# A change to a kernel

A Trainium2 kernel in raw Bass for eight cores. Each change is traced through the code before it is run; then its result is given, and at the end why.

## The inputs

From the reference program:

~~~python
D_MODEL = 1024
BATCH = 8
SEQ = 4096
DEPTH = 2
N_MIXERS = 2
D_FF = 2816
CONV_WIDTH = 31
ATTN_GROUPS = ((128, 1), (512, 4), (2048, 16))
N_GROUPS = len(ATTN_GROUPS)
HEADS_PER_GROUP = 8
HEAD_DIM = 128
QKV_COLS = N_GROUPS * 3 * HEADS_PER_GROUP * HEAD_DIM
ATTN_OUT = HEADS_PER_GROUP * HEAD_DIM
ATTN_BLOCK = 128
NORM_EPS = 1e-6
N_CONV_LAYERS = (DEPTH + N_MIXERS - 1) // N_MIXERS
N_ATTN_LAYERS = DEPTH // N_MIXERS
kernel_name = "hybrid_conformer_conv_dilated_attn_macaron"
def setup_inputs(seed: int = 0) -> dict:
    key = jax.random.key(seed)
    ks = jax.random.split(key, 16)
    nrm = lambda k, shape, scale: jax.random.normal(k, shape, jnp.float32) * scale
    return {
        "x": nrm(ks[0], (BATCH, SEQ, D_MODEL), 1.0),
        "norm_g": 1.0 + nrm(ks[1], (DEPTH, 3, D_MODEL), 0.02),
        "ffn_w_in": nrm(ks[2], (DEPTH, 2, D_MODEL, 2 * D_FF), D_MODEL ** -0.5),
        "ffn_w_out": nrm(ks[3], (DEPTH, 2, D_FF, D_MODEL), D_FF ** -0.5),
        "conv_w_pw1": nrm(ks[4], (N_CONV_LAYERS, D_MODEL, 2 * D_MODEL), D_MODEL ** -0.5),
        "conv_b_pw1": nrm(ks[5], (N_CONV_LAYERS, 2 * D_MODEL), 0.01),
        "conv_w_dw": nrm(ks[6], (N_CONV_LAYERS, CONV_WIDTH, D_MODEL), CONV_WIDTH ** -0.5),
        "conv_b_dw": nrm(ks[7], (N_CONV_LAYERS, D_MODEL), 0.01),
        "conv_norm_g": 1.0 + nrm(ks[8], (N_CONV_LAYERS, D_MODEL), 0.02),
        "conv_w_pw2": nrm(ks[9], (N_CONV_LAYERS, D_MODEL, D_MODEL), D_MODEL ** -0.5),
        "conv_b_pw2": nrm(ks[10], (N_CONV_LAYERS, D_MODEL), 0.01),
        "attn_w_qkv": nrm(ks[11], (N_ATTN_LAYERS, D_MODEL, QKV_COLS), D_MODEL ** -0.5),
        "attn_q_norm": 1.0 + nrm(ks[12], (N_ATTN_LAYERS, N_GROUPS, HEAD_DIM), 0.02),
        "attn_k_norm": 1.0 + nrm(ks[13], (N_ATTN_LAYERS, N_GROUPS, HEAD_DIM), 0.02),
        "attn_w_o": nrm(ks[14], (N_ATTN_LAYERS, ATTN_OUT, D_MODEL), ATTN_OUT ** -0.5),
    }
~~~

## The kernel

This version passes the check below. Parts that the changes do not touch are left out, as marked.

~~~python
import contextlib
import numpy as np
import concourse.bass as bass
import concourse.mybir as mybir
from concourse.bass_utils import run_bass_kernel_spmd
F32 = mybir.dt.float32
BF16 = mybir.dt.bfloat16
AF = mybir.ActivationFunctionType
ALU = mybir.AluOpType
P = 128
D = 1024
DC = 8
FF = 2816
FC = 22
T = 512
S = 4096
NT = S // T
NP = NT // 2
NHEAD = 8
# ... lines 20 to 22 left out
SH = 9
TW = SH * P
UH = 8
UW = UH + 256
# ... lines 27 to 38 left out
RING6 = (0, 1, 2, 3, 4, 5)
# ... lines 40 to 51 left out
class Kern:
# ... lines 53 to 59 left out
        self.at = {}
        self.sg_keys = []
        self.build()
    def sem(self, name):
        return self.nc.alloc_semaphore(name=name)
    def dram_in(self, name, shape, dt=F32):
        return self.nc.dram_tensor(name, list(shape), dt, kind="ExternalInput").ap()
# ... lines 67 to 134 left out
    def take(self, key, banks, frees=1):
        before = []
# ... lines 137 to 143 left out
        self.at[key] = (lead, self.nfull[lead], self.nfree[lead])
        return before
    def ring(self, ring, n=1):
        i = self.pos.get(ring, 0)
        self.pos[ring] = i + n
        return [ring[(i + j) % len(ring)] for j in range(n)]
    def full(self, key):
        b, f, r = self.at[key]
        return self.bank_full[b], f
    def free(self, key):
        b, f, r = self.at[key]
        return self.bank_free[b], r
    def bank(self, key):
        return self.ps[:, self.at[key][0], :]
    def claim(self, e, key, banks, frees=1):
        for k in self.take(key, banks, frees):
            e.wait_ge(*self.free(k))
        return self.ps[:, banks[0], :]
# ... lines 162 to 182 left out
    def slot_free(self, e, kind, k):
        r = RA if kind == "A" else RB
        if k >= r:
            e.wait_ge(*self.full(self.at[kind, k - r]))
# ... lines 187 to 195 left out
    def sp_fill(self, e, m):
        kind, k, idx = self.seq[m]
        r = RA if kind == "A" else RB
        if m < self.ncast:
            src = self.d_wa[idx] if kind == "A" else self.d_wb[idx]
            for i, c0, w in self.parts_of[m]:
                if i >= RS:
                    e.wait_ge(self.s_cast, i - RS + 1)
                e.dma_start(out=self.stage[i % RS][:, 0:w], in_=src[:, c0:c0 + w]).then_inc(self.s_st[i % RS], 16)
# ... lines 205 to 229 left out
    def sp_late_load(self, e, n):
# ... lines 231 to 238 left out
        src = self.d_wa[idx] if kind == "A" else self.d_wb[idx]
        e.dma_start(out=self.stage[i][:, 0:w], in_=src[:, c0:c0 + w]).then_inc(self.s_late_in[i], 16)
# ... lines 241 to 259 left out
    def build(self):
        nc = self.nc
        self.d_x = self.dram_in("x", [NT, P, DC * T])
        d_cols = self.dram_in("cols", [P, 144])
# ... lines 264 to 268 left out
        self.d_out = nc.dram_tensor("out", [NT, P, DC * T], F32, kind="ExternalOutput").ap()
        self.wA = nc.dram_tensor("wA", [NA, P, 2048], BF16).ap()
        self.wB = nc.dram_tensor("wB", [NB, P, FF], BF16).ap()
        self.xs = nc.dram_tensor("xs", [NT, P, DC * T], F32).ap()
        self.qk_s = nc.dram_tensor("qk_s", [3, NHEAD, 2, P, S], BF16).ap()
        self.v_s = nc.dram_tensor("v_s", [3, NHEAD, P, S], BF16).ap()
# ... lines 275 to 281 stand in the diff
        self.s_slot = {"A": [self.sem(f"slotA_loaded{i}") for i in range(RA)],
                       "B": [self.sem(f"slotB_loaded{i}") for i in range(RB)]}
        self.s_cst = {"A": [self.sem(f"cast_storedA{i}") for i in range(RA)],
                      "B": [self.sem(f"cast_storedB{i}") for i in range(RB)]}
# ... lines 286 to 300 left out
        self.s_xs = [self.sem(f"xs_stored{i}") for i in range(2)]
        self.s_tmade = self.sem("table_made")
        self.s_tst = [self.sem(f"table_stored{i}") for i in range(2)]
        self.s_dg = [self.sem(f"table_loaded{i}") for i in range(RD)]
# ... lines 305 to 313 stand in the diff
        self.s_zs = self.sem("conv_silu")
        self.s_v = [[self.sem(f"v_read{s}_{k}") for k in range(4)] for s in range(2)]
        self.s_sqh = self.sem("qk_square")
        self.s_r2 = self.sem("qk_rstd")
        self.s_qst = [self.sem(f"qk_stored{i}") for i in range(RQ)]
        self.s_vst = [self.sem(f"v_stored{i}") for i in range(2)]
        with contextlib.ExitStack() as top:
            sb = lambda name, shape, dt: top.enter_context(nc.sbuf_tensor(name, list(shape), dt))
            self.ps = top.enter_context(nc.psum_tensor("ps", [P, 8, 512], F32))
            self.ident_b = sb("ident_b", [P, P], BF16)
            self.onesd_b = sb("onesd_b", [P, P], BF16)
            self.ones_b = sb("ones_b", [P, P], BF16)
            self.cols = sb("cols_t", [P, 144], F32)
# ... lines 327 to 330 left out
            self.g32 = self.cols[:, 0:48].rearrange("p (d g) -> p d g", g=6)
            self.bcol = self.cols[:, 48:72].rearrange("p (d g) -> p d g", g=3)
            self.cvb = self.cols[:, 72:104]
            self.cvg = self.cols[:, 104:136]
            self.qkcol = self.cols[:, 136:142]
            with contextlib.ExitStack() as es:
                sb1 = lambda name, shape, dt: es.enter_context(nc.sbuf_tensor(name, list(shape), dt))
                self.setup(sb1("sqf", [P, 2 * P + 32], F32), d_cols, d_sq)
            with contextlib.ExitStack() as es:
                sbp = lambda name, shape, dt: es.enter_context(nc.sbuf_tensor("p1_" + name, list(shape), dt))
# ... lines 341 to 368 left out
    def setup(self, sqf, d_cols, d_sq):
        nc = self.nc
        def sp(e):
            e.dma_start(out=self.cols[:, :], in_=d_cols).then_inc(self.s_setup[0], 16)
            e.dma_start(out=sqf[:, :], in_=d_sq).then_inc(self.s_setup[1], 16)
        def pool(e):
            e.memset(self.ones_b[:, :], 1.0).then_inc(self.s_const, 1)
            e.memset(self.epsc[:, 0:1], float(D * EPS)).then_inc(self.s_const, 1)
# ... lines 377 to 379 left out
            e.tensor_copy(out=self.onesd_b[:, :], in_=sqf[:, P:2 * P]).then_inc(self.s_const, 1)
            e.tensor_copy(out=self.i32[:, :], in_=sqf[:, 2 * P:2 * P + 32]).then_inc(self.s_const, 1)
        def dve(e):
            e.wait_ge(self.s_setup[0], 16)
            e.tensor_scalar(out=self.cols[:, 0:48], in0=self.cols[:, 0:48], scalar1=float(np.sqrt(D)),
                            scalar2=None, op0=ALU.mult).then_inc(self.s_const, 1)
            e.tensor_scalar(out=self.cols[:, 104:136], in0=self.cols[:, 104:136], scalar1=float(np.sqrt(D)),
                            scalar2=None, op0=ALU.mult).then_inc(self.s_const, 1)
# ... lines 388 to 393 left out
    def alloc_common(self, sbp, ns):
        self.slotsA = sbp("slotsA", [P, RA * 2048], BF16)
        self.slotsB = sbp("slotsB", [P, RB * FF], BF16)
        self.xT = [sbp(f"xT{i}", [P, DC, T], F32) for i in range(ns)]
        self.sq = [[sbp(f"sq{s}{i}", [P, T], F32) for i in range(2)] for s in range(2)]
        self.acc = [sbp(f"acc{i}", [P, T], F32) for i in range(2)]
        self.accb = [sbp(f"accb{i}", [P, T], BF16) for i in range(2)]
        self.h = [sbp(f"h{i}", [P, DC, T], BF16) for i in range(2)]
        self.rstd = [sbp(f"rstd{i}", [P, T], F32) for i in range(2)]
        self.Gf = sbp("G", [P, 2 * FC * T], BF16)
        self.G = [self.Gf[:, i * FC * T:(i + 1) * FC * T].rearrange("p (j t) -> p j t", t=T) for i in range(2)]
        self.sg = [sbp(f"sg{i}", [P, T], F32) for i in range(3)]
    def alloc_phase1(self, sbp):
        self.stage = [sbp(f"stage{i}", [P, PART], F32) for i in range(RS)]
        self.late = [self.stage[3 + i][:, :].bitcast(BF16) for i in range(2)]
        self.U = sbp("U", [P, CG, UW], BF16)
        self.wcol = self.U[:, :, :].rearrange("p g m -> p (g m)")[:, 0:2 * CG * 36].bitcast(F32)
        own = sbp("tables", [P, 8 * TW], BF16)
        self.tab = [own[:, i * TW:(i + 1) * TW] for i in range(8)]
        self.tab += [self.Gf[:, 16384 + i * TW:16384 + (i + 1) * TW] for i in range(RD - 8)]
        self.h0 = [own[:, i * 4096:(i + 1) * 4096].rearrange("p (d t) -> p d t", t=T) for i in range(2)]
# ... lines 415 to 420 stand in the diff
        self.qst = [self.Gf[:, 9216 + i * 1024:9216 + (i + 1) * 1024] for i in range(RQ)]
        self.vst = [self.Gf[:, 13312 + i * 4096:13312 + (i + 1) * 4096] for i in range(2)]
    def act_square(self, e, s, n, dc, src):
        if dc == 0:
            if n:
                e.wait_ge(self.s_acc[s], 7 * n)
            e.activation(out=self.acc[s][:, :], in_=src, func=AF.Square).then_inc(self.s_sq[s], 1)
# ... lines 428 to 431 left out
        e.activation(out=self.sq[s][q % 2][:, :], in_=src, func=AF.Square).then_inc(self.s_sq[s], 1)
    def pool_sum(self, e, s, n, dc):
# ... lines 434 to 439 left out
        dst = self.acc[s]
        if dc == DC - 1:
            dst = self.accb[s]
            if n:
                e.wait_ge(*self.full(("ones", s, n - 1)))
        e.tensor_tensor(out=dst[:, :], in0=self.acc[s][:, :], in1=self.sq[s][q % 2][:, :], op=ALU.add).then_inc(self.s_acc[s], 1)
    def pe_ones(self, e, s, n, ring):
        key = ("ones", s, n)
        o = self.claim(e, key, self.ring(ring))
        e.wait_ge(self.s_acc[s], 7 * (n + 1))
        e.matmul(o, self.ones_b[:, :], self.accb[s][:, :], start=True, stop=True).then_inc(self.full(key)[0], 1)
# ... lines 451 to 455 left out
    def act_rstd(self, e, s, n):
        key = ("ones", s, n)
# ... lines 458 to 462 left out
        e.activation(out=r[:, :], in_=self.bank(key), func=AF.Ln, bias=self.epsc[:, 0:1]).then_inc(self.free(key)[0], 1)
        e.wait_ge(*self.free(key))
        e.activation(out=r[:, :], in_=r[:, :], func=AF.Exp, scale=-0.5).then_inc(self.s_rstd[s], 1)
    def dve_h(self, e, s, n, dc, xT, gi):
        if dc == 0:
            e.wait_ge(self.s_rstd[s], n + 1)
        e.scalar_tensor_tensor(out=self.h[s][:, dc, :], in0=xT[:, dc, :], scalar=self.g32[:, dc, gi:gi + 1],
                               in1=self.rstd[s][:, :], op0=ALU.mult, op1=ALU.mult).then_inc(self.s_h[s], 1)
# ... lines 471 to 502 left out
    def pe_in_set(self, e, p, st, s, js, k0, n):
        units = []
        for j in js:
            self.ready(e, "A", k0 + j)
            for half in (0, 1):
                key = ("i", p, st, s, j, half)
                units.append((key, self.blk(k0 + j), half))
                if n is None:
                    o = self.claim(e, key, self.ring(RING6))
                    for dc in range(DC):
                        ins = e.matmul(o, units[-1][1][:, dc, half * 128:(half + 1) * 128], self.h[s][:, dc, :],
                                       start=(dc == 0), stop=(dc == DC - 1))
                    ins.then_inc(self.full(key)[0], 1)
# ... lines 516 to 519 left out
        for dc in range(DC):
            e.wait_ge(self.s_h[s], 8 * n + dc + 1)
            for key, w, half in units:
                if dc == 0:
                    self.claim(e, key, self.ring(RING6))
                ins = e.matmul(self.bank(key), w[:, dc, half * 128:(half + 1) * 128], self.h[s][:, dc, :],
                               start=(dc == 0), stop=(dc == DC - 1))
                if dc == DC - 1:
                    ins.then_inc(self.full(key)[0], 1)
            if dc == 2 and s == 0 and (st != "F0" or p == 0):
                self.pe_ones(e, 1, n, Y2)
    def pe_out(self, e, p, st):
        k0 = self.b0(p, st)
        for gi in range(4):
            for s in (0, 1):
                for dc in (2 * gi, 2 * gi + 1):
# ... lines 536 to 538 left out
                    o = self.claim(e, key, self.ring(Y2))
                    for j in range(FC):
                        if dc == 0:
                            e.wait_ge(*self.free(("i", p, st, s, j, 1)))
                        ins = e.matmul(o, w[:, j, :], self.G[s][:, j, :], start=(j == 0), stop=(j == FC - 1))
                        if (gi, s, dc, j) == (3, 1, 6, 13) and st != "F3":
                            self.pe_ones(e, 0, self.ev(p, st), RING6)
                    ins.then_inc(self.full(key)[0], 1)
            for dc in (2 * gi, 2 * gi + 1):
                self.at["B", k0 + dc] = ("y", p, st, 1, dc)
    def pe_conv(self, e, p):
        for g in range(CG):
            m = p * CG + g
# ... lines 552 to 562 stand in the diff
                ins = e.matmul(o, w[:, sh * P:(sh + 1) * P], self.U[:, g, UH - sh:UH - sh + 256], start=(sh == 0), stop=(sh == SH - 1))
            if g % 2 == 1:
# ... lines 565 to 573 stand in the diff
    def dcount(self, p, g):
        per = len(range(g % RD, CG, RD))
        return p * per + g // RD + 1
    def pe_co(self, e, p):
        k0 = self.b0(p, "CO")
        wv = lambda dc: self.slot("B", k0 + dc // 2)[:, 0:2048].rearrange("p (q a c) -> p q a c", q=2, c=128)[:, dc % 2]
        for b in range(4):
# ... lines 581 to 587 stand in the diff
                    self.claim(e, key, self.ring(RING6))
                ins = e.matmul(self.bank(key), wv(dc)[:, c, :], self.h[0][:, c, :], start=(c == 0), stop=(c == DC - 1))
                if c == DC - 1:
                    ins.then_inc(self.full(key)[0], 1)
        for s, dcs in ((0, (6, 7)), (1, range(DC))):
            for dc in dcs:
                key = ("c", p, s, dc)
# ... lines 595 to 601 stand in the diff
                    self.pe_ones(e, 0, self.ev(p, "CO"), RING6)
        for b in range(4):
            self.at["B", k0 + b] = ("c", p, 1, 2 * b + 1)
    def pe_qk_mm(self, e, p, u, s, banks):
# ... lines 606 to 610 left out
        for dc in range(DC):
# ... lines 612 to 615 left out
            ins = e.matmul(self.ps[:, banks[s], :], w[:, dc, which * 128:(which + 1) * 128], h[s][:, dc, :],
                           start=(dc == 0), stop=(dc == DC - 1))
        if s == 1:
            ins.then_inc(self.full(("q1", p, u))[0], 1)
    def pe_qk_ones(self, e, p, u):
        key = ("q2", p, u)
        v = p * NU + u
        banks = self.ring(Y2, 2)
        self.claim(e, key, banks)
        e.wait_ge(self.s_sqh, v + 1)
        for s in (0, 1):
            ins = e.matmul(self.ps[:, banks[s], :], self.ones_b[:, :], self.sqh[v % 3][:, s * T:(s + 1) * T], start=True, stop=True)
        ins.then_inc(self.full(key)[0], 1)
    def pe_qk(self, e, p):
        k0 = self.a0(p, "Q")
        lead = []
        self.pos[RING6] = 0
# ... lines 633 to 658 left out
    def pe_v(self, e, p):
        k0 = self.a0(p, "V")
        for d in range(6):
# ... lines 662 to 667 left out
            for s in (0, 1):
                for b in range(4):
                    key = ("v", p, d, s, b)
                    o = self.claim(e, key, self.ring(RING6))
                    for dc in range(DC):
                        ins = e.matmul(o, h[s][:, dc, b * 128:(b + 1) * 128], w[:, dc], start=(dc == 0), stop=(dc == DC - 1))
                    ins.then_inc(self.full(key)[0], 1)
# ... lines 675 to 677 left out
    def act_p1(self, e):
        self.sgi = {k: i for i, k in enumerate(self.sg_keys)}
        self.after_setup(e)
        for s in range(2):
            for i, (a, b) in enumerate(((0, 2), (2, 8))):
                e.dma_start(out=self.xT[s][:, a:b, :].rearrange("p a t -> p (a t)"),
                            in_=self.d_x[s][:, a * T:b * T]).then_inc(self.s_x0[s][i], 16)
# ... lines 685 to 713 left out
    def act_in(self, e, p, st):
# ... lines 715 to 717 left out
        for s, j in self.units(st):
# ... lines 719 to 724 left out
            if st == "CI":
                e.activation(out=self.sg[v % 3][:, :], in_=self.bank(b), func=AF.Sigmoid,
                             bias=self.bcol[:, j, 1:2]).then_inc(self.free(b)[0], 1)
                if s == 1 and j >= 1:
                    self.act_u_store(e, p, j - 1)
                if s == 1 and j >= 2:
                    self.act_U(e, p, j - 2)
            else:
                e.activation(out=self.sg[v % 3][:, :], in_=self.bank(b), func=AF.Silu).then_inc(self.free(b)[0], 1)
# ... lines 734 to 747 stand in the diff
    def act_out(self, e, p, st):
        n = self.ev(p, st)
        for gi in range(4):
            for s in (0, 1):
                for dc in (2 * gi, 2 * gi + 1):
                    if (s, dc) == (1, 6):
                        self.act_rstd(e, 0, n)
                    e.wait_ge(*self.free(("y", p, st, s, dc)))
# ... lines 756 to 775 stand in the diff
        if p:
            e.wait_ge(self.s_zn, 8 * p)
        e.activation(out=self.zr[:, :], in_=self.bank(key)[:, 0:256], func=AF.Ln, bias=self.epsc[:, 0:1]).then_inc(self.free(key)[0], 1)
        e.wait_ge(*self.free(key))
        e.activation(out=self.zr[:, :], in_=self.zr[:, :], func=AF.Exp, scale=-0.5).then_inc(self.s_zr, 1)
        self.act_warm(e, AF.Silu)
        for m in range(8):
# ... lines 783 to 785 left out
            e.wait_ge(self.s_ust[i], self.ust_count(p, m + 8))
            e.activation(out=self.ust[i][:, :].rearrange("p (g m) -> p g m", g=8),
# ... lines 788 to 799 left out
    def act_qk(self, e, p):
        self.act_rstd(e, 1, self.ev_in(p, "Q"))
        for u in range(NU + 1):
            if u < NU:
                key = ("q1", p, u)
                v = p * NU + u
                b = self.at[key][0]
# ... lines 807 to 809 left out
                e.activation(out=self.sqh[v % 3].rearrange("p (s t) -> p s t", s=2), in_=self.ps[:, b:b + 2, :],
                             func=AF.Square).then_inc(self.s_sqh, 1)
            if 0 <= u - 1 < NU:
# ... lines 813 to 819 left out
                e.activation(out=r.rearrange("p (s t) -> p s t", s=2), in_=self.ps[:, b:b + 2, :], func=AF.Ln,
                             bias=self.epsc[:, 1:2]).then_inc(self.free(key)[0], 1)
                e.wait_ge(*self.free(key))
                e.activation(out=r, in_=r, func=AF.Exp, scale=-0.5).then_inc(self.s_r2, 1)
    def sp_qk_store(self, e, p, u):
# ... lines 825 to 828 left out
        dst = self.qk_s[g, hh, which]
        if g == 0:
            e.dma_start(out=dst[:, p * 1024:(p + 1) * 1024], in_=self.qst[v % RQ]).then_inc(self.s_qst[v % RQ], 16)
# ... lines 832 to 845 left out
    def act_v_store(self, e, p, d):
        g, half = QG[d // 2], d % 2
        src = self.vst[d % 2]
        e.wait_ge(*self.free(("v", p, d, 1, 3)))
        if g == 2:
            for hh in range(4):
                e.dma_start(out=self.v2_s[half * 4 + hh, p * 256:(p + 1) * 256].rearrange("(s m) c -> m s c", s=2),
                            in_=src[:, hh * 1024:(hh + 1) * 1024].rearrange("m (s c) -> m s c", s=2)).then_inc(self.s_vst[d % 2], 16)
        else:
            e.dma_start(out=self.v_s[g, half * 4:half * 4 + 4, :, p * 1024:(p + 1) * 1024].rearrange("h m c -> m h c"),
                        in_=src.rearrange("m (h c) -> m h c", h=4)).then_inc(self.s_vst[d % 2], 16)
    def vst_count(self, p, d):
        per = 2 * 16 + 64
        before = {0: 0, 1: 0, 2: 16, 3: 16, 4: 80, 5: 80}[d]
# ... lines 860 to 877 left out
    def dve_in(self, e, p, st, gi=None):
# ... lines 879 to 884 left out
        for s, j in self.units(st):
# ... lines 886 to 888 left out
            e.tensor_tensor(out=self.G[s][:, j, :], in0=self.bank(u), in1=self.sg[self.sgi[u] % 3][:, :],
                            op=ALU.mult).then_inc(self.free(u)[0], 1)
# ... lines 891 to 897 left out
    def dve_out(self, e, p, st, gi):
        n = self.ev(p, st) if gi is not None else None
        for g2 in range(4):
            for s in (0, 1):
                for dc in (2 * g2, 2 * g2 + 1):
# ... lines 903 to 905 left out
                    e.scalar_tensor_tensor(out=x[:, dc, :], in0=self.bank(key), scalar=0.5, in1=x[:, dc, :],
                                           op0=ALU.mult, op1=ALU.add).then_inc(self.free(key)[0], 1)
# ... lines 908 to 913 left out
    def dve_ci(self, e, p):
# ... lines 915 to 917 left out
        for s, c in self.units("CI"):
# ... lines 919 to 921 left out
            i = c % 4
            if s == 0 and (p or c >= 4):
                e.wait_ge(self.s_ust[i], self.ust_count(p, c))
            e.scalar_tensor_tensor(out=self.ust[i][:, :].rearrange("p (q s m) -> p s q m", q=4, s=2)[:, s],
# ... lines 926 to 954 stand in the diff
            for dc in range(DC):
                key = ("c", p, s, dc)
                e.wait_ge(*self.full(key))
                e.scalar_tensor_tensor(out=self.xT[s][:, dc, :], in0=self.bank(key), scalar=self.bcol[:, dc, 2:3],
                                       in1=self.xT[s][:, dc, :], op0=ALU.add, op1=ALU.add).then_inc(self.free(key)[0], 1)
# ... lines 960 to 962 left out
    def dve_qk(self, e, p):
# ... lines 964 to 966 left out
        for u in range(NU):
# ... lines 968 to 971 left out
            b = self.at[key][0]
# ... lines 973 to 976 left out
            for s in (0, 1):
# ... lines 978 to 982 left out
                e.scalar_tensor_tensor(out=out, in0=self.ps[:, b + s, :].rearrange("p (q m) -> p q m", q=4),
                                       scalar=self.qkcol[:, col:col + 1],
                                       in1=self.r2[v % 3][:, s * T:(s + 1) * T].rearrange("p (q m) -> p q m", q=4),
                                       op0=ALU.mult, op1=ALU.mult).then_inc(self.free(key)[0], 1)
    def dve_v(self, e, p):
        for d in range(6):
            if p or d >= 2:
                e.wait_ge(self.s_vst[d % 2], self.vst_count(p, d))
            for s in (0, 1):
                for b in range(4):
# ... lines 993 to 995 left out
                    e.tensor_copy(out=self.vst[d % 2].rearrange("p (h c) -> p h c", h=4)[:, :, o:o + 128],
                                  in_=self.bank(key).rearrange("p (h c) -> p h c", h=4)).then_inc(self.free(key)[0], 1)
# ... lines 998 to 1026 left out
    def pool_in(self, e, p, st):
        if st == "CI":
            if p:
                e.wait_ge(*self.full(("cv", p - 1, 15)))
                e.tensor_copy(out=self.U[:, :, 0:UH], in_=self.U[:, :, 256:UW]).then_inc(self.s_halo, 1)
            else:
                e.wait_ge(self.s_tmade, CG)
                e.memset(self.U[:, :, 0:UH], 0.0).then_inc(self.s_halo, 1)
# ... lines 1035 to 1042 left out
    def pool_table(self, e, g):
# ... lines 1044 to 1047 left out
        e.tensor_tensor(out=self.tab[g % 2].rearrange("p (x c) -> p x c", c=32),
                        in0=self.i32[:, :].unsqueeze(1).to_broadcast([P, 36, 32]),
                        in1=self.wcol[:, g * 36:(g + 1) * 36].unsqueeze(2).to_broadcast([P, 36, 32]),
                        op=ALU.mult).then_inc(self.s_tmade, 1)
    def pool_out(self, e, p, st):
        first = self.place["B", self.b0(p, st)]
        for gi in range(4):
            for s in (0, 1):
                for dc in (2 * gi, 2 * gi + 1):
                    self.pool_sum(e, s, self.ev(p, st), dc)
# ... lines 1058 to 1070 stand in the diff
            e.tensor_tensor(out=dst[:, :], in0=self.sg[2][:, :], in1=self.sg[c % 2][:, :], op=ALU.add).then_inc(self.s_zacc, 1)
    def pool_co(self, e, p):
        for s in (0, 1):
            for dc in range(DC):
# ... lines 1075 to 1087 left out
    def pool_v(self, e, p):
        first = self.place["A", self.a0(p, "V")]
        for d in range(6):
            self.pool_casts(e, self.reach(first + 2 * d))
            if d in (1, 2) and p + 1 < NP:
                for dc in range(DC):
                    self.pool_sum(e, d - 1, self.ev(p + 1, "X"), dc)
    def sp_p1(self, e):
        self.after_setup(e)
        e.dma_start(out=self.wcol, in_=self.d_wcol).then_inc(self.s_wcol, 16)
        for p in range(NP):
            self.late_n = 0
            at = lambda st: self.place["A", self.a0(p, st)]
# ... lines 1101 to 1130 left out
        for s in (0, 1):
            e.wait_ge(self.s_xs[s], 16 * NP)
# ... lines 1133 to 1150 left out
    def sp_table(self, e, p, g):
        i = g % RD
        if g >= RD:
            e.wait_ge(*self.full(("cv", p, (g - RD) // 2)))
        elif i >= 8:
            e.wait_ge(*self.full(("y", p, "F0", 1, DC - 1)))
        elif p:
# ... lines 1158 to 1161 left out
    def vo_store(self, e, p, m, q):
        s, k = divmod(m, 4)
        e.dma_start(out=self.vo_d[2 * p + s][:, 8 * k:8 * k + 8, q, :],
                    in_=self.ust[m % 4][q * 32:(q + 1) * 32, :].rearrange("r (g m) -> r g m", g=8)).then_inc(self.s_ust[m % 4], 16)
    def sp_vo_store(self, e, p, m):
        e.wait_ge(self.s_zs, 8 * p + m + 1)
        for q in (0, 1):
            self.vo_store(e, p, m, q)
# ... lines 1170 to 1179 stand in the diff
        self.qb = [[sbp(f"q{g}{i}", [P, S], BF16) for i in range(2)] for g in range(3)]
        self.kb = [[sbp(f"k{g}{i}", [P, S], BF16) for i in range(2)] for g in range(3)]
        self.vb = [[sbp(f"v{g}{i}", [P, S], BF16) for i in range(2)] for g in range(3)]
        self.Pt = [sbp(f"Pt{i}", [P, 1024], BF16) for i in range(4)]
        self.og = sbp("og", [P, S], F32)
        self.lg = sbp("lg", [P, S], F32)
        self.lt = [sbp(f"lt{i}", [P, T], F32) for i in range(2)]
        self.ot = [sbp(f"ot{i}", [P, T], F32) for i in range(2)]
        self.aost = [sbp(f"aost{i}", [P, T], BF16) for i in range(4)]
# ... lines 1189 to 1258 left out
    def pe_scores(self, e, un):
# ... lines 1260 to 1266 left out
        key = ("s", un)
        banks = self.ring(S4, 2)
        self.claim(e, key, banks)
        if g == 2:
            for t in (0, 1):
# ... lines 1272 to 1276 left out
                ins = e.matmul(o[:, 0:384], self.ident_b[:, :], self.mask[:, 4, 0:384], start=False, stop=True)
        else:
            for kk, qc, kp, kc, vp, vc in self.blocks(un):
# ... lines 1280 to 1283 left out
                if kk % 2 == 1:
                    m = 2 * g + (1 if x == 0 and (g == 1 or kk == 1) else 0)
                    ins = e.matmul(self.ps[:, banks[kk // 2], :], self.ident_b[:, :], self.mask[:, m, :], start=False, stop=True)
        ins.then_inc(self.full(key)[0], 1)
    def pe_pv(self, e, un, n):
# ... lines 1289 to 1301 left out
        if g == 2:
            pv = pt[:, 0:768].rearrange("p (t c) -> p t c", t=2)
            for t in (0, 1):
                vo = lambda b: v[:, ((b * 4 + 2 * a2 + t) * 4 + x) * 128:((b * 4 + 2 * a2 + t) * 4 + x + 1) * 128]
                e.matmul(o[:, t * 256:t * 256 + 256], vo(0), pv[:, t, 0:256], start=(t == 0), stop=False)
                ins = e.matmul(o[:, t * 256 + 128:t * 256 + 256], vo(1), pv[:, t, 256:384], start=False, stop=(t == 1))
            ins.then_inc(self.full(ko)[0], 1)
# ... lines 1309 to 1319 left out
        for kk, qc, kp, kc, vp, vc in self.blocks(un):
            e.matmul(ov[:, kk], v[:, vp * 128:(vp + 1) * 128], pv[:, kk, 0], start=(g == 0 and kk == 0), stop=False)
            ins = e.matmul(ov[:, kk], v[:, vc * 128:(vc + 1) * 128], pv[:, kk, 1], start=False, stop=(g == 1 and kk == 3))
        if g == 1:
            ins.then_inc(self.full(ko)[0], 1)
        for w in (0, 1):
# ... lines 1326 to 1328 left out
            ins = e.matmul(l, self.ones_b[:, :], rhs, start=(g == 0 and w == 0), stop=(g == 1 and w == 1))
        if g == 1:
            ins.then_inc(self.full(kl)[0], 1)
# ... lines 1332 to 1369 left out
    def dve_p2(self, e):
        e.wait_ge(self.s_maskb, 19)
        n = 0
        for hh in range(NHEAD):
            for x in range(4):
                for a2 in (0, 1):
# ... lines 1376 to 1383 left out
                    e.tensor_copy(out=self.og[:, c:c + 512], in_=self.bank(("o", un))).then_inc(self.free(("o", un))[0], 1)
                    e.wait_ge(*self.full(("l", un)))
                    e.tensor_copy(out=self.lg[:, c:c + 512], in_=self.bank(("l", un))).then_inc(self.free(("l", un))[0], 1)
# ... lines 1387 to 1390 left out
            for i in range(NT):
# ... lines 1392 to 1397 left out
                e.tensor_tensor(out=view(self.lt[n % 2][:, :]), in0=view(self.bank(kl)), in1=kept(self.lg), op=ALU.add).then_inc(self.free(kl)[0], 1)
# ... lines 1399 to 1401 left out
                e.tensor_tensor(out=view(self.ot[n % 2][:, :]), in0=view(self.bank(ko)), in1=kept(self.og), op=ALU.add).then_inc(self.free(ko)[0], 1)
# ... lines 1403 to 1408 left out
    def dve_fin(self, e, n):
# ... lines 1410 to 1413 left out
        e.tensor_tensor(out=self.aost[n % 4][:, :], in0=self.ot[n % 2][:, :], in1=self.lt[n % 2][:, :], op=ALU.mult).then_inc(self.s_ao, 1)
# ... lines 1415 to 1428 left out
    def sp_p3(self, e):
# ... lines 1430 to 1437 left out
        for i in range(4):
            e.wait_ge(self.s_out[i], 64 * NP // 2)
# ... lines 1440 to 1445 left out
    def pe_wo(self, e, p):
        k0 = self.b0(p, "WO")
        for s in (0, 1):
            for dc in range(DC):
# ... lines 1450 to 1455 left out
                for hh in range(NHEAD):
                    ins = e.matmul(o, w[:, hh, :], self.aot[s][:, hh, :], start=(hh == 0), stop=(hh == NHEAD - 1))
                ins.then_inc(self.full(key)[0], 1)
# ... lines 1459 to 1480 left out
    def dve_p3(self, e):
        for p in range(NP):
            n = self.ev(p, "WO")
            for s in (0, 1):
                i = 2 * p + s
                e.wait_ge(self.s_x3[i % 4], 16 * (p // 2 + 1))
                for dc in range(DC):
# ... lines 1488 to 1490 left out
                    e.tensor_tensor(out=x, in0=self.bank(key), in1=x, op=ALU.add).then_inc(self.free(key)[0], 1)
# ... lines 1492 to 1496 left out
    def pool_p3(self, e):
        for p in range(NP):
# ... lines 1499 to 1502 left out
def make_in_maps(inputs):
    f = lambda a: np.ascontiguousarray(np.asarray(a, dtype=np.float32))
    win = f(inputs["ffn_w_in"]).reshape(4, D, 2 * FF)
    wout = f(inputs["ffn_w_out"]).reshape(4, FF, D)
    pw1, pw2 = f(inputs["conv_w_pw1"]).reshape(D, 2 * D), f(inputs["conv_w_pw2"]).reshape(D, D)
    qkv, wo = f(inputs["attn_w_qkv"]).reshape(D, 9216), f(inputs["attn_w_o"]).reshape(D, D)
    def two(w, ca, cb):
        return np.concatenate([w[:, ca:ca + 128], w[:, cb:cb + 128]], axis=1).reshape(DC, P, 256).transpose(1, 0, 2).reshape(P, 2048)
    wa = np.zeros((NA, P, 2048), np.float32)
# ... lines 1512 to 1517 stand in the diff
        for hh in range(8):
            wa[96 + 8 * g + hh] = two(qkv, g * 3072 + hh * 128, g * 3072 + 1024 + hh * 128)
        for j in range(4):
            c0 = g * 3072 + 2048 + j * 256
            wa[120 + 4 * g + j] = two(qkv, c0, c0 + 128)
    wb = np.zeros((NB, P, FF), np.float32)
    for li in range(4):
        for dc in range(8):
            wb[li * 8 + dc] = wout[li][:, dc * 128:(dc + 1) * 128].reshape(FC, P, 128).transpose(1, 0, 2).reshape(P, FF)
    for w, i0 in ((pw2, 32), (wo, 36)):
        for b in range(4):
            wb[i0 + b, :, 0:2048] = w[:, b * 256:(b + 1) * 256].reshape(DC, P, 2, 128).transpose(1, 2, 0, 3).reshape(P, 2048)
    chunk = lambda v: v.reshape(DC, P).T
    by32 = lambda v: np.tile(v.reshape(CG, 32).T, (4, 1))
    b1 = f(inputs["conv_b_pw1"]).reshape(2, D)
# ... lines 1533 to 1539 stand in the diff
    cols[:, 139:142] = f(inputs["attn_k_norm"]).reshape(3, 128).T
    wd = f(inputs["conv_w_dw"]).reshape(CW, CG, 32)
    wcol = np.zeros((4, 32, CG, 36), np.float32)
    for q in range(4):
        for x in range(36):
            lag = x - q
            if 0 <= lag <= CW - 1:
                wcol[q, :, :, x] = wd[CW - 1 - lag].T
    r = np.arange(P)
    sq = np.zeros((P, 2 * P + 32), np.float32)
    sq[:, 0:P] = np.eye(P, dtype=np.float32)
    sq[:, P:2 * P] = (r[:, None] // 32 == r[None, :] // 32)
    sq[:, 2 * P:] = (r[:, None] % 32 == np.arange(32)[None, :])
    tau = 4 * (r % 32) + r // 32
    pieces = []
    for t in (tau, r):
        pieces.append(np.where(t[:, None] >= t[None, :], 0.0, NEG))
        pieces.append(np.where(t[None, :] >= t[:, None], 0.0, NEG))
    pieces.append(np.full((P, P), NEG))
    masks = np.concatenate(pieces, axis=1)
    shared = {"cols": cols, "squares": sq, "masks": f(masks),
              "wcol": f(wcol.reshape(P, CG * 36)), "wa": wa, "wb": wb}
    x = f(inputs["x"])
    maps = []
    for c in range(8):
        m = dict(shared)
        m["x"] = f(x[c].reshape(NT, P, 4, DC, P).transpose(0, 4, 3, 2, 1).reshape(NT, P, DC * T))
        maps.append(m)
    return maps
def unpermute(out):
    return np.ascontiguousarray(out.reshape(NT, P, DC, 4, P).transpose(0, 4, 3, 2, 1).reshape(S, D))
# ... lines 1571 to 1577 left out
~~~

## The check

Each version is built for the chip and then run in the instruction-level simulator with its race detector on. The run must end, and the outputs must be finite and agree with the reference within bounds. A version can fail by a data race, a semaphore race, a deadlock, NaN or inf, wrong values, a read of memory that it has not written, or a refusal by the build. The simulator fills memory that was never written with NaN and refuses most reads of bytes that still belong to an earlier tile. The race detector takes semaphore waits and drains, with what follows from them, as order. Queue order serves between TensorE's matmuls and transposes, except in the row-tile case below; on another engine it does not order a compute instruction's write after an earlier compute instruction's read, whatever the distance. It also counts as data races, when nothing orders them, two engines on one PSUM bank and 32-partition quadrant, reads included; two matmuls from different row tiles of one tiling mode into one bank and quadrant; and two Pool instructions in which different Q7 cores both read or both write the same 16 partitions, the cores being counted from each operand's start partition. A wait on an engine's compute instruction covers its earlier compute instructions. Most reads of SBUF or PSUM bytes last written under another tensor's name are refused, padding included.

## Change 1, to the kernel above

~~~diff
--- before.py
+++ after.py
@@ -275,7 +275,7 @@
         self.v2_s = nc.dram_tensor("v2_s", [NHEAD, S // 4, 512], BF16).ap()
         self.ao_s = nc.dram_tensor("ao_s", [NT, P, NHEAD, T], BF16).ap()
         self.dg_s = nc.dram_tensor("dg_s", [CG, P, TW], BF16).ap()
-        self.u_d = nc.dram_tensor("u_d", [NP, DC, P, 1024], BF16).ap()
+        self.u_d = nc.dram_tensor("u_d", [NP, DC, 4, P, 256], BF16).ap()
         self.vo_d = nc.dram_tensor("vo_d", [NT, CG, CG, 4, P], BF16).ap()
         self.bank_full = [self.sem(f"bank_full{i}") for i in range(8)]
         self.bank_free = [self.sem(f"bank_free{i}") for i in range(8)]
@@ -305,9 +305,7 @@
         self.s_ust = [self.sem(f"u_stored{i}") for i in range(4)]
         self.s_U = [self.sem(f"u_read{i}") for i in range(4)]
         self.s_halo = self.sem("halo_in_u")
-        self.s_zsq = self.sem("conv_squares")
         self.s_zacc = self.sem("conv_squares_added")
-        self.s_zg = self.sem("conv_weighted")
         self.s_zr = self.sem("conv_rstd")
         self.s_warm = self.sem("act_table_warmed")
         self.s_zn = self.sem("conv_normed")
@@ -415,6 +413,7 @@
         self.z = self.Gf[:, 0:16384].bitcast(F32).rearrange("p (g m) -> p g m", m=256)
         self.ust = [sbp(f"ust{i}", [P, 1024], BF16) for i in range(4)]
         self.zaccb = sbp("zaccb", [P, T], BF16)
+        self.zq = [self.accb[0], self.accb[1]]
         self.zr = sbp("zr", [P, 256], F32)
         self.r2 = [self.Gf[:, i * 2048:(i + 1) * 2048].bitcast(F32) for i in range(3)]
         self.sqh = [self.Gf[:, 6144 + i * 1024:6144 + (i + 1) * 1024] for i in range(3)]
@@ -552,11 +551,11 @@
             if g == 0:
                 e.wait_ge(self.s_halo, p + 1)
             if g % 8 == 0:
-                e.wait_ge(self.s_U[g // 8], 128 * (p + 1))
+                e.wait_ge(self.s_U[g // 8], 32 * (p + 1))
             e.wait_ge(self.s_dg[self.dslot(g)], 16 * self.dcount(p, g))
             key = ("cv", p, g // 2)
             if g % 2 == 0:
-                self.claim(e, key, self.ring(RING6))
+                self.claim(e, key, self.ring(RING6), 4)
             o = self.bank(key)[:, (g % 2) * 256:(g % 2) * 256 + 256]
             w = self.tab[self.dslot(g)]
             for sh in range(SH):
@@ -565,9 +564,12 @@
                 ins.then_inc(self.full(key)[0], 1)
         key = ("zones", p)
         o = self.claim(e, key, self.ring(Y2))[:, 0:256]
-        e.wait_ge(self.s_zacc, 15 * (p + 1))
-        for i in range(2):
-            ins = e.matmul(o, self.onesd_b[:, :], self.zaccb[:, i * 256:(i + 1) * 256], start=(i == 0), stop=(i == 1))
+        e.wait_ge(self.s_zacc, 13 * (p + 1))
+        for part, src in enumerate((self.zaccb, self.zq[0], self.zq[1])):
+            if part:
+                e.wait_ge(*self.squared(p, 13 + part))
+            for i in range(2):
+                ins = e.matmul(o, self.onesd_b[:, :], src[:, i * 256:(i + 1) * 256], start=(part + i == 0), stop=(part + i == 3))
         ins.then_inc(self.full(key)[0], 1)
     def dslot(self, g):
         return g % RD
@@ -581,7 +583,7 @@
             self.ready(e, "B", k0 + b)
         for c in range(DC):
             if c % 2 == 0:
-                e.wait_ge(self.s_v[0][c // 2], 64 * (p + 1))
+                e.wait_ge(self.s_v[0][c // 2], 32 * (p + 1))
             for dc in range(6):
                 key = ("c", p, 0, dc)
                 if c == 0:
@@ -595,7 +597,7 @@
                 o = self.claim(e, key, self.ring(Y2))
                 for c in range(DC):
                     if s == 1 and dc == 0 and c % 2 == 0:
-                        e.wait_ge(self.s_v[1][c // 2], 64 * (p + 1))
+                        e.wait_ge(self.s_v[1][c // 2], 32 * (p + 1))
                     ins = e.matmul(o, wv(dc)[:, c, :], self.h[s][:, c, :], start=(c == 0), stop=(c == DC - 1))
                 ins.then_inc(self.full(key)[0], 1)
                 if (s, dc) == (1, 1):
@@ -734,14 +736,14 @@
     def act_u_store(self, e, p, c):
         e.wait_ge(*self.free(("i", p, "CI", 1, c, 0)))
         e.wait_ge(*self.free(("i", p, "CI", 0, c, 0)))
-        e.dma_start(out=self.u_d[p, c], in_=self.ust[c % 4][:, :]).then_inc(self.s_ust[c % 4], 16)
+        e.dma_start(out=self.u_d[p, c].rearrange("q i m -> i q m"),
+                    in_=self.ust[c % 4][:, :].rearrange("i (q m) -> i q m", q=4)).then_inc(self.s_ust[c % 4], 16)
     def act_U(self, e, p, c):
         e.wait_ge(self.s_ust[c % 4], self.ust_count(p, c) + 16)
         if c == 0:
             e.wait_ge(self.s_halo, p + 1)
-        for q in range(4):
-            e.dma_start(out=self.U[q * 32:(q + 1) * 32, 4 * c:4 * c + 4, UH:UW],
-                        in_=self.u_d[p, c].rearrange("(j r) (q m) -> q r j m", r=32, q=4)[q]).then_inc(self.s_U[c // 2], 16)
+        e.dma_start(out=self.U[:, 4 * c:4 * c + 4, UH:UW],
+                    in_=self.u_d[p, c].rearrange("q (r j) m -> (q r) j m", j=4)).then_inc(self.s_U[c // 2], 16)
     def done_sg(self, v):
         key = self.sg_keys[v]
         return self.free(key if key[2] != "CI" else key[:5] + (0,))
@@ -756,20 +758,25 @@
                     self.act_square(e, s, n, dc, self.xT[s][:, dc, :])
     def act_conv(self, e, p):
         self.act_u_store(e, p, DC - 1)
-        self.act_U(e, p, DC - 2)
-        self.act_U(e, p, DC - 1)
         for c in range(16):
-            e.wait_ge(*self.free(("cv", p, c)))
+            key = ("cv", p, c)
+            e.wait_ge(*self.full(key))
             dst = self.sg[2]
-            if c:
-                q = 15 * p + c - 1
+            if c >= 14:
+                dst = self.zq[c - 14]
+            elif c:
+                q = 13 * p + c - 1
                 if q >= 2:
                     e.wait_ge(self.s_zacc, q - 1)
                 dst = self.sg[c % 2]
             elif p:
-                e.wait_ge(self.s_zacc, 15 * p)
-            e.activation(out=dst[:, :].rearrange("p (g m) -> p g m", g=2), in_=self.z[:, 2 * c:2 * c + 2, :],
-                         func=AF.Square).then_inc(self.s_zsq, 1)
+                e.wait_ge(self.s_zacc, 13 * p)
+            for i in (0, 1):
+                g = 2 * c + i
+                e.activation(out=dst[:, i * 256:(i + 1) * 256], in_=self.bank(key)[:, i * 256:(i + 1) * 256], func=AF.Square,
+                             bias=self.cvb[:, g:g + 1]).then_inc(self.free(key)[0], 1)
+            if c in (0, 1):
+                self.act_U(e, p, DC - 2 + c)
         key = ("zones", p)
         self.act_warm(e, AF.Ln)
         e.wait_ge(*self.full(key))
@@ -926,29 +933,27 @@
                                    in0=self.bank(a).rearrange("p (q m) -> p q m", q=4), scalar=self.bcol[:, c, 0:1],
                                    in1=self.sg[self.sgi[g] % 3][:, :].rearrange("p (q m) -> p q m", q=4),
                                    op0=ALU.add, op1=ALU.mult).then_inc(self.free(a)[0], 1)
+    def squared(self, p, c):
+        b, f, r = self.at["cv", p, c]
+        return self.bank_free[b], r - 2
     def dve_conv(self, e, p):
         for c in range(16):
             key = ("cv", p, c)
-            e.wait_ge(*self.full(key))
-            e.tensor_tensor(out=self.z[:, 2 * c:2 * c + 2, :], in0=self.bank(key).rearrange("p (g m) -> p g m", g=2),
-                            in1=self.cvb[:, 2 * c:2 * c + 2].unsqueeze(2).to_broadcast([P, 2, 256]),
-                            op=ALU.add).then_inc(self.free(key)[0], 1)
-            if c >= 2:
-                self.dve_zg(e, p, c - 2)
-        self.dve_zg(e, p, 14)
-        self.dve_zg(e, p, 15)
+            e.wait_ge(*self.squared(p, c))
+            for i in (0, 1):
+                g = 2 * c + i
+                e.scalar_tensor_tensor(out=self.z[:, g, :], in0=self.bank(key)[:, i * 256:(i + 1) * 256],
+                                       scalar=self.cvb[:, g:g + 1], in1=self.cvg[:, g:g + 1].to_broadcast([P, 256]),
+                                       op0=ALU.add, op1=ALU.mult).then_inc(self.free(key)[0], 1)
         e.wait_ge(self.s_zr, p + 1)
-        e.wait_ge(self.s_zg, 16 * (p + 1))
+        e.wait_ge(*self.free(("cv", p, 15)))
+        for c in range(10, 15):
+            e.wait_ge(*self.free(("cv", p, c)))
         for s in (0, 1):
             for k in range(4):
                 zz = self.z[:, 8 * k:8 * k + 8, s * 128:(s + 1) * 128]
                 e.tensor_tensor(out=zz, in0=zz, in1=self.zr[:, s * 128:(s + 1) * 128].unsqueeze(1).to_broadcast([P, 8, 128]),
                                 op=ALU.mult).then_inc(self.s_zn, 1)
-    def dve_zg(self, e, p, c):
-        zz = self.z[:, 2 * c:2 * c + 2, :]
-        e.wait_ge(self.s_zsq, 16 * p + c + 1)
-        e.tensor_tensor(out=zz, in0=zz, in1=self.cvg[:, 2 * c:2 * c + 2].unsqueeze(2).to_broadcast([P, 2, 256]),
-                        op=ALU.mult).then_inc(self.s_zg, 1)
     def dve_co(self, e, p):
         n = self.ev(p, "CO")
         for s in (0, 1):
@@ -1058,13 +1063,14 @@
             self.pool_casts(e, min(self.reach(first + 2 * gi + 2), first + (6, 8, 11, 14)[gi]))
     def pool_conv(self, e, p):
         self.pool_casts(e, self.reach(self.place["A", self.a0(p, "CI")] + 8))
-        for c in range(1, 16):
-            q = 15 * p + c - 1
-            e.wait_ge(self.s_zsq, 16 * p + c + 1)
+        e.wait_ge(*self.squared(p, 0))
+        for c in range(1, 14):
+            q = 13 * p + c - 1
+            e.wait_ge(*self.squared(p, c))
             if q:
                 e.wait_ge(self.s_zacc, q)
             dst = self.sg[2]
-            if c == 15:
+            if c == 13:
                 dst = self.zaccb
                 if p:
                     e.wait_ge(*self.full(("zones", p - 1)))
@@ -1170,10 +1176,9 @@
     def sp_vo_read(self, e, p, m):
         s, k = divmod(m, 4)
         e.wait_ge(self.s_ust[m % 4], self.ust_count(p, m + 8) + 64)
-        for j in range(4):
-            src = self.vo_d[2 * p + s].rearrange("r (c j) q m -> j r c (q m)", j=4)[j]
-            e.dma_start(out=self.h[s][j * 32:(j + 1) * 32, 2 * k:2 * k + 2, :],
-                        in_=src[:, 2 * k:2 * k + 2]).then_inc(self.s_v[s][k], 16)
+        for c in (2 * k, 2 * k + 1):
+            e.dma_start(out=self.h[s][:, c, :],
+                        in_=self.vo_d[2 * p + s].rearrange("r (c j) q m -> c r j (q m)", j=4)[c]).then_inc(self.s_v[s][k], 16)
     def ust_count(self, p, n):
         return p * 160 + (16 * (n // 4) if n < 8 else 32 + 64 * ((n - 8) // 4))
     def alloc_phase2(self, sbp):
@@ -1512,6 +1517,9 @@
     for li in range(4):
         for j in range(FC):
             wa[li * 22 + j] = two(win[li], j * 128, FF + j * 128)
+    mixed = lambda v: v.reshape(v.shape[:-1] + (DC, 4, 32)).swapaxes(-1, -2).reshape(v.shape)
+    pw1 = np.concatenate([mixed(pw1[:, :D]), mixed(pw1[:, D:])], axis=1)
+    pw2 = mixed(pw2.T).T
     for c in range(8):
         wa[88 + c] = two(pw1, c * 128, D + c * 128)
     for g in range(3):
@@ -1533,7 +1541,7 @@
     cols = np.zeros((P, 144), np.float32)
     ng = f(inputs["norm_g"]).reshape(6, D)
     cols[:, 0:48] = np.stack([chunk(ng[g]) for g in range(6)], axis=2).reshape(P, 48)
-    cols[:, 48:72] = np.stack([chunk(b1[0]), chunk(b1[1]), chunk(f(inputs["conv_b_pw2"]).reshape(D))], axis=2).reshape(P, 24)
+    cols[:, 48:72] = np.stack([chunk(mixed(b1[0])), chunk(mixed(b1[1])), chunk(f(inputs["conv_b_pw2"]).reshape(D))], axis=2).reshape(P, 24)
     cols[:, 72:104] = by32(f(inputs["conv_b_dw"]).reshape(D))
     cols[:, 104:136] = by32(f(inputs["conv_norm_g"]).reshape(D))
     cols[:, 136:139] = f(inputs["attn_q_norm"]).reshape(3, 128).T
~~~

### Trace

1. Hunks in order.
 - `u_d` becomes `[NP, DC, 4, P, 256]`.
 - `s_zsq` and `s_zg` go.
 - `zq` names `accb[0]`, `accb[1]`.
 - `pe_conv`: `s_U` threshold 128 to 32, `cv` claims with 4 frees, and `zones` sums `zaccb`, `zq[0]`, `zq[1]`.
 - `pe_co`: `s_v` threshold 64 to 32.
 - `act_u_store` and `act_U`: new layouts, one load per chunk.
 - `act_conv`: squares straight from PSUM; two `act_U` calls move.
 - `squared` is new. `dve_conv` fuses bias and weight; `dve_zg` goes.
 - `pool_conv` does 13 adds.
 - `sp_vo_read`: two DMAs instead of four.
 - Host: `mixed` permutes pw1, its biases, and the rows of pw2.

2. U layout. `ust` column is q*256 + s*128 + m, so the `"i (q m)"` view [128, 4, 256] goes to `"q i m -> i q m"` of the same shape. The load `"q (r j) m -> (q r) j m"` has strides q 32768, r 1024, j 256. With 32 values of r, 32 * 1024 = 32768, so (q r) merges to 128 rows. Result: U[q*32+r, 4c+j] gets channel slot i = 4r+j. `mixed` reshapes to (DC, 4, 32) and swaps, so slot 4r+j holds old channel j*32+r, and group 4c+j, lane r is channel (4c+j)*32 + r. That is what the unchanged `by32` and `wcol` use. Both pw1 halves and both biases are permuted alike.

3. Return layout. `"r (c j) q m -> c r j (q m)"[c]` is [32, 4, 512] with strides r 16384 and j 512; they cannot merge, since 4 * 512 is 2048. The destination `self.h[s][:, c, :]` is [128, 512]. In flat order, element (r, j) lands on partition 4r+j, which matches `mixed(pw2.T).T`. Does unequal rank get refused? The Trainium skill chooses the engine count from each side's slowest dimension separately, and mentions DMA copies whose two sides have dims split differently. It does not say whether this builder demands equal shapes. Counts are equal, 65536. This stays a residual risk.

4. DMA counts. `act_U` posts 16 per c, two c per `s_U[c//2]`, hence 32 per p. `sp_vo_read` posts 2 * 16 on `s_v[s][k]`, hence 32. Each wait asks for the whole total, so partial completions of two transfers cannot satisfy it. Store m covers groups 8k..8k+7, exactly chunks 2k and 2k+1. `s_ust` still gets 16 per u store and 64 per output chunk, so `ust_count` holds.

5. Do the moved `act_U` calls deadlock? PE first needs `s_U[3]` at g=24. ACT issues U 6 after the squares of cv 0 and U 7 after cv 1, which PE finishes by g=3 with only `s_U[0]`. The store of chunk 6 was issued when j=7 passed in `act_in`; chunk 7 is stored first in `act_conv`. The old p readers of U are behind `s_halo`, waited at c=0 on the same queue and set after `full(("cv", p - 1, 15))`. No cycle.

6. Bank counters. A cv key now gets two ACT increments and two DVE ones. With r the total, `squared` waits r-2, reached only after both squares, as the DVE reads first wait for r-2 themselves. The previous tenant of that bank ended at r-4, and PE claimed only after that. So no other increment can meet the wait. ACT and DVE never read one bank together: DVE on cv c waits for ACT's pair. PE reuses the bank after all four.

7. `act_conv` trips. c=0 writes `sg[2]`; for p=1 it waits `s_zacc` 13. c=1: q=13p, `sg[1]`; at p=1 the wait is 12, while the previous tenant of `sg[1]` was c=13, add number 13. The c=0 wait for 13 has already closed that. c=3 at p=0: q=2, waits 1, the add that read c=1. c=13: q=12, waits 11, the add of c=11. Against earlier `dve_ci` reads of `sg`, `act_u_store(DC-1)` waits both final free increments. Squares use bias `cvb`, hence (conv + b)^2, unweighted as before.

8. Pool: c=1 waits `squared(p, 0)`, then `squared(p, 1)`; in-place `sg[2]` waits `s_zacc` q. c=13 writes `zaccb`, count 13(p+1), after the previous `zones`. PE's 13(p+1) agrees. ACT reuses `sg` in a later stage after waiting `full(("zones", p))`, which is behind the last Pool add.

9. Is `accb` free when c=14, 15 write it? Its last reader is an earlier `pe_ones` on PE; ACT's wait on `full(("cv", p, 14))` covers PE's earlier instructions, and PE itself waited for Pool's write. RAW: PE waits `squared(p, 14)` and `squared(p, 15)` for parts 1 and 2. Next writer: `pool_sum` for CO at dc=7, which printed lines guard only with `full(("ones", s, n - 1))`. Yet its input is the square of xT after `dve_conv`'s successor `dve_co` waited `full(("c", p, s, dc))`, a PE instruction behind `zones`. Part of that chain (the `s_sq` wait) is in left-out lines, but the sum cannot be right without it.

10. Accumulation flags: part+i==0 only for (0,0); part+i==3 only for (2,1). One start, one stop, six matmuls into 256 columns of one Y2 bank.

11. DVE: `scalar_tensor_tensor` takes one PSUM input, a scalar column, and a stride-0 SBUF broadcast; the output is fp32 SBUF. It gives (conv + b)*g, the old product. The removed `full` wait follows through ACT, so overwriting the G overlay stays behind PE's reads. Before the in-place multiply by `zr`, DVE waits `free` of cv 15 and of 10..14, covering all its z writes. `zr` comes from ACT through `s_zr`. ACT no longer reads z before the Silu pass; that pass's own wait on `s_zn` lies in left-out lines and guarded the same normalised data before.

12. `s_zsq` and `s_zg` have no remaining printed uses. `zq` adds no space.

13. Weighing: no unordered access, count error or permutation error appears. The riskiest new access is the ACT write into `accb`, closed by `e.wait_ge(*self.full(key))` before it and the `c` matmul chain after. The remaining doubt is the [128, 512] against [32, 4, 512] DMA at build. A pass is forecast.

Verdict before the run: it passes the check (chance of passing: 77 in 100).

### Result

The version passed the check. It also gave the right result on a Trainium2 chip.

## Why change 1 passed

A near version failed with a data race:

~~~text
PsumBankConflict: PSUM bank conflict (core 0): Activation READ(ps) and the earlier DVE READ(ps) both use PSUM bank 1, partitions 0-31, and nothing orders them: the earlier instruction is DVE instruction #112 and engine Activation is only synchronized with DVE instructions through #110.
[cut]
~~~

From that version to this one:

~~~diff
--- before.py
+++ after.py
@@ -568,5 +568,5 @@
         for part, src in enumerate((self.zaccb, self.zq[0], self.zq[1])):
             if part:
-                e.wait_ge(*self.free(("cv", p, 13 + part)))
+                e.wait_ge(*self.squared(p, 13 + part))
             for i in range(2):
                 ins = e.matmul(o, self.onesd_b[:, :], src[:, i * 256:(i + 1) * 256], start=(part + i == 0), stop=(part + i == 3))
@@ -934,8 +934,11 @@
                                    in1=self.sg[self.sgi[g] % 3][:, :].rearrange("p (q m) -> p q m", q=4),
                                    op0=ALU.add, op1=ALU.mult).then_inc(self.free(a)[0], 1)
+    def squared(self, p, c):
+        b, f, r = self.at["cv", p, c]
+        return self.bank_free[b], r - 2
     def dve_conv(self, e, p):
         for c in range(16):
             key = ("cv", p, c)
-            e.wait_ge(*self.full(key))
+            e.wait_ge(*self.squared(p, c))
             for i in (0, 1):
                 g = 2 * c + i
@@ -1061,8 +1064,8 @@
     def pool_conv(self, e, p):
         self.pool_casts(e, self.reach(self.place["A", self.a0(p, "CI")] + 8))
-        e.wait_ge(*self.free(("cv", p, 0)))
+        e.wait_ge(*self.squared(p, 0))
         for c in range(1, 14):
             q = 13 * p + c - 1
-            e.wait_ge(*self.free(("cv", p, c)))
+            e.wait_ge(*self.squared(p, c))
             if q:
                 e.wait_ge(self.s_zacc, q)
~~~

The easiest place to break is the `cv` bank. ACT's Square and DVE's `scalar_tensor_tensor` now both read `self.bank(key)`, and both post to `bank_free`, so the claim carries 4 frees. Two engines reading one PSUM bank and 32-partition quadrant conflict, reads included; the check says so, and the Trainium skill's PSUM page measured ScalarE-read with VectorE-read raising the error on the chip.

What keeps it right is `e.wait_ge(*self.squared(p, c))` in `dve_conv`, with `squared` returning `self.bank_free[b], r - 2`. DVE starts only after ACT's two squares have posted. PE's next claim of the bank waits for the full `r`, so a later ACT read follows DVE's last read.

In the near version DVE waited only `e.wait_ge(*self.full(key))`, as ACT does. Both could read at once. The message names exactly that: Activation READ(ps) against DVE READ(ps) on bank 1, partitions 0-31, ordered only through DVE instruction #110 while the read was #112.

With both engines free to post in any order, a count of `r - 2` would not prove the squares done; the DVE wait is also what makes the `squared` waits of PE and Pool sound. In the kernel before the change only DVE read the `cv` results from PSUM; ACT squared `self.z` from SBUF.

The trace in hindsight. The forecast was right. Step 6 decided it: "`squared` waits r-2, reached only after both squares, as the DVE reads first wait for r-2 themselves", with "ACT and DVE never read one bank together".

Recounting against the code agrees: 13 adds for c=1 to 13, 32 on `s_U` and on `s_v`, four frees per `cv` key, six matmuls into `zones`.

The pass settles step 3's doubt: the [128, 512] against [32, 4, 512] DMA builds and gives the right values. Step 9 rested partly on the left-out `s_sq` wait, and step 11 on the left-out `s_zn` wait of the Silu pass.

To carry over. When a change makes a second engine read a PSUM bank that one engine evacuated before, check that one reader waits for the other's completion, since two reads of one bank and quadrant conflict. Where both post to one semaphore, check that an intermediate count can be reached in only one order.
